# Transformer layer with latent attention, a convolution branch and expert-choice routed experts

A Trainium2 kernel in raw Bass, and a series of changes to it. Each change is traced through the code, then its result is given.

The kernel runs one layer over 512 sample tokens and 128 prompt tokens, held as five tiles of 128 rows: modulated norm, latent attention with a convolution branch, output projection, a router, 16 experts and a final norm. Each engine has its own instruction stream, and only the named semaphores order one stream against another. The router ends with row indices in `idxc` and weights in `gates`, announced by `sel_sb` at 2, while the scalar engine stores the residual to `acc_d` and the normed rows to `hn_d`. For each expert the Pool engine gathers rows into `xg`, the tensor engine runs three matmul groups with the Silu and products done by the scalar and vector engines, the scalar engine writes `yw`, and Pool scatters `yw` into `acc_d` with an accumulating DMA. The sync engine streams expert weights into six slots and, after `scat` reaches `16 * E`, reloads `acc_d` for the final norm.

## The kernel

This version passes the check below. Parts that the changes do not touch are left out, as marked.

~~~python
from contextlib import ExitStack
import concourse.bass as bass
from concourse import mybir
F32 = mybir.dt.float32
U32 = mybir.dt.uint32
ALU = mybir.AluOpType
ACT = mybir.ActivationFunctionType
AX = mybir.AxisListType.X
P = 128
D = 1024
KD = D // P
NS, NP = 512, 128
NT = NS + NP
TT = NT // P
CTX = 256
NK = CTX + NT
KS = CTX + NS
H, DN, DR, DV = 8, 64, 32, 64
DQK = DN + DR
QR, KR, CC, W = 768, 256, 512, 31
QC, KC, CT = QR // P, KR // P, CC // P
GRID = 64
E, F = 16, 1024
CS, CP = 2 * NS // E, 2 * NP // E
C = CS + CP
EPS = 1e-6
PAD = (W - 1) // 2
GW = PAD + NS + PAD + NP + PAD
CW = NS + PAD + NP
CP0 = NS + PAD
V_C, V_CCTX, V_AG, V_FG, V_QG, V_KG, V_CB, V_LG, V_LB, V_BM = 0, 8, 16, 24, 32, 38, 40, 44, 48, 52
VR = V_BM + 48
NMOD = 6
HALF = 12
SLOT = 4 * F
SLOTS = 6
def layer(nc, x_prompt, x_sample, cache_ckv, cache_krope, c, c_ctx, w_mod, b_mod, attn_norm_g, w_in,
# ... lines 38 to 40 left out
    with ctx:
        def sb(name, n, dt=F32):
            return ctx.enter_context(nc.sbuf_tensor(name, [P, n], dt))
        def sem(name):
            return ctx.enter_context(nc.semaphore(name))
# ... lines 46 to 48 left out
        V = ring[:, 4608:4608 + 7 * 512].rearrange("p (t n) -> p t n", t=7)
# ... lines 50 to 57 left out
        QT = xr[:, :].rearrange("p (h n) -> p h n", h=H)
# ... lines 59 to 66 left out
        PT = hr[:, 0:1536].rearrange("p (b n) -> p b n", b=2)
        On = hr[:, 1536:4096].rearrange("p (t n) -> p t n", t=TT)
        xn2 = hr[:, 0:2048].rearrange("p (b n) -> p b n", b=2)
        gtmp = hr[:, 2048:3072].rearrange("p (b n) -> p b n", b=2)
        h2T = hr[:, 3072:5120].rearrange("p (b k n) -> p b k n", b=2, k=KD)
# ... lines 72 to 95 left out
        cact = sb("cond_silu", 16)[:, :].rearrange("p (g k) -> p g k", g=2)
        modc = sb("modulation", 96)[:, :].rearrange("p (m g) -> p m g", g=2)
        A1 = sb("scale1", 16)[:, :].rearrange("p (k g) -> p k g", g=2)
        A2 = sb("scale2", 16)[:, :].rearrange("p (k g) -> p k g", g=2)
        ss = sb("sum_squares", 8)
        rs = sb("rstd", 8)
        rq = sb("rstd_q", 8)
        mx = sb("row_max", 2)
        nb = sb("exp_bias", 2)
        psm = sb("exp_sum", 2)
        rin = sb("exp_sum_inv", 2)
        wr = sb("w_router", KD * E)[:, :].rearrange("p (k n) -> p k n", k=KD)
        aff = sb("affinity", 2 * E)[:, :].rearrange("p (b n) -> p b n", b=2)
        affn = sb("affinity_n", 2 * E)[:, :].rearrange("p (b n) -> p b n", b=2)
        sm = sb("router_stats", 8)
        idxf = sb("choice_f", E)
        idxc = sb("choice", E, U32)
        gates = sb("gates", E)
        flag = sb("flag", 1)
        xg = wkr[:, 0:D]
        yw = wkr[:, D:2 * D]
        xsT = gvr[:, 0:KD * C].rearrange("p (k n) -> p k n", k=KD)
        eh = gvr[:, 640:640 + KD * C].rearrange("p (k n) -> p k n", k=KD)
        esil = gvr[:, 1280:1280 + KD * C].rearrange("p (k n) -> p k n", k=KD)
        A2f = gvr[:, 1920:1920 + KD * C].rearrange("p (k n) -> p k n", k=KD)
        S2f = ckr[:, 0:KD * C].rearrange("p (k n) -> p k n", k=KD)
        G2f = ckr[:, 640:640 + KD * C].rearrange("p (k n) -> p k n", k=KD)
        yT = wikr[:, 0:KD * C].rearrange("p (k n) -> p k n", k=KD)
        xmod = wikr[:, 640:640 + KD * C].rearrange("p (k n) -> p k n", k=KD)
        fgb = wikr[:, 1280:1280 + D]
        affT = kr[0:E, 0:NT]
        topv = ckr[0:E, 1280:1280 + C]
        topi = ckr[0:E, 1360:1360 + C].bitcast(U32)
        topf = ckr[0:E, 1440:1440 + C]
        diag = ckr[:, 1520:1520 + 256].rearrange("p (b n) -> p b n", b=2)
        ost = wikr[:, 1536:1536 + 288]
        ps = ctx.enter_context(nc.psum_tensor("ps", [P, 8 * 512], F32))
        def bank(b, lo=0, hi=512, p=P, p0=0):
            return ps[p0:p, b * 512 + lo:b * 512 + hi]
        acc_d = nc.dram_tensor("residual", [NT, D], F32, kind="Internal").ap()
        hn_d = nc.dram_tensor("normed", [NT, D], F32, kind="Internal").ap()
        names = """ld_small ld_cache ld_x0 ld_x1 ld_x2 ld_x3 ld_x4 ld_glu ld_winq ld_winkv ld_wkv ld_wq ld_wout
        ld_router ld_fg vecT_ps vecT_sb cact_ok sqx rstdx_s rstdx xn_ok mod_ps mod1 mod2 a1_ok hT_ps hTa hTd
        tr_ctx ctx_sb glu_pad glu_mul conv_ops conv_done pj ev sq_ok qst kvs kvs_r kvr ckv_ok rotk krt kT_rope
        rk_step wq_ok rotq rq_step rope_a ln_mean ln_d ln_sq ln_var ln_s ln_r ln_n ln_out qs_s qs_r qu_done
        nk_ps nk_sb out_kv diag_ok g1_ps g1_sb s_ps smax nb_ok exp_ok t_ps pta ptd pv_ps rin_ok o_ok at_ps ata atd
        op_ps g1m x1_ok x1sq x1s x1r x1n out_x1 out_hn0 out_hn1 out_hn2 out_hn3 out_hn4 xt_ps h2a h2d lg_ps lmax lexp lrec affn_ok aff_ps affT_ok
        topk sel sel_ps sel_sb full_ok sm_free a2_ok
        gath xt2_ps xm1 xs_ok a_ps u_ps sil h_ok y_ps yT_ok yt_ps yw_ok yw_free scat
        ld_acc0 ld_acc1 ld_acc2 ld_acc3 ld_acc4 fsq fsr frec fin_ok out_y gcol_ok""".split()
        s = {n: sem(n) for n in names}
        wmod_ld = [sem(f"wmod_ld{j}") for j in range(4)]
        slot_ld = [sem(f"slot_ld{j}") for j in range(SLOTS)]
        block = ctx.enter_context(nc.Block())
        wmod_v = w_mod[0].rearrange("(k p) n -> p k n", p=P)
        win_v = w_in[0].rearrange("(k p) n -> p k n", p=P)
        wm_buf = [wm_a, wm_c, wm_h, wm_a] + [[wm_c, wm_x, wm_a][j % 3] for j in range(8)]
        wm_sem = [0, 1, 2, 0] + [[1, 3, 0][j % 3] for j in range(8)]
        wm_cnt = [16 * (wm_sem[:j + 1].count(wm_sem[j])) for j in range(HALF)]
        wm_prev = [max([i for i in range(j) if wm_sem[i] == wm_sem[j]], default=None) for j in range(HALF)]
        def rope_units(u):
            return 4 * (u // 5) + min(u % 5, 4)
        @block.sync
        def _(sp):
            def load_mod(j):
                if wm_prev[j] is not None:
                    sp.wait_ge(s["mod_ps"], wm_prev[j] + 1)
                sp.dma_start(wm_buf[j], wmod_v[:, :, 512 * j:512 * j + 512]).then_inc(wmod_ld[wm_sem[j]], 16)
            def load_heads(dst, src, chunks, a, b, done):
                for k in range(chunks):
                    rows = src[0, k * P:(k + 1) * P, :].rearrange("p (h f) -> p h f", h=H)
                    for lo, w, col in ((0, a, 0), (a, b, H * a)):
                        sp.dma_start(dst[:, k, col:col + H * w].rearrange("p (h f) -> p h f", h=H),
                                     rows[:, :, lo:lo + w]).then_inc(done, 16)
# ... lines 170 to 193 left out
            def slots(e, wait):
                for n in range(SLOTS):
                    w = [w_gate, w_gate, w_up, w_up, w_down, w_down][n]
                    wait(n)
                    dst = ring[:, n * SLOT:(n + 1) * SLOT].rearrange("p (k n) -> p k n", k=4)
                    src = w[0, e].rearrange("(k p) n -> p k n", p=P) if isinstance(e, int) else \
                        w[0, bass.ds(e, 1)].rearrange("o (k p) n -> p (o k) n", p=P)
                    sp.dma_start(dst, src[:, 4 * (n % 2):4 * (n % 2) + 4, :]).then_inc(slot_ld[n], 16)
            def wait_first(n):
                if n == 0:
                    sp.wait_ge(s["pv_ps"], H * TT)
                if n == 4:
                    sp.wait_ge(s["op_ps"], TT)
            slots(0, wait_first)
            with sp.Fori(1, E) as e:
                slots(e, lambda n: sp.wait_ge(s[["a_ps", "u_ps", "y_ps"][n // 2]], e))
            sp.wait_ge(s["scat"], 16 * E)
            for t in range(TT):
                sp.dma_start(x[:, t, :], acc_d[t * P:(t + 1) * P, :]).then_inc(s[f"ld_acc{t}"], 16)
            for t in range(TT):
                sp.wait_ge(s["fin_ok"], t + 1)
# ... lines 215 to 219 left out
        def _(pe):
# ... lines 221 to 259 left out
            def q_stat(i):
                pe.wait_ge(s["sq_ok"], i + 1)
                if i == 0:
                    pe.wait_ge(s["ctx_sb"], 1)
                for t in range(TT):
                    last = mm(bank(4, t, t + 1), sq[:, i % 3, t * P:(t + 1) * P], ones[:, 0:1],
                              start=(i == 0 and t == 0), stop=(i == QC - 1), skip_group_check=True)
                last.then_inc(s["qst"], 1)
            for i in range(17):
# ... lines 269 to 276 left out
                for lo, hi, b in ((0, NS, 2 * (i % 2)), (NS, NT, 2 * (i % 2) + 1)):
                    for k in range(KD):
# ... lines 279 to 283 left out
                        else:
                            M = P if i < 16 else DR
# ... lines 286 to 359 left out
            def scores(u):
                h, t = divmod(u, TT)
                if u >= 2:
                    pe.wait_ge(s["exp_ok"], u - 1)
                b = 2 * (u % 2)
                q = QT[0:DQK, h, t * P:(t + 1) * P]
                if t < 4:
                    mm(bank(b), q, kT[0:DQK, h, 0:512], start=True, stop=True)
                    mm(bank(b + 1, 0, KS - 512), q, kT[0:DQK, h, 512:KS], start=True, stop=True).then_inc(s["s_ps"], 1)
                else:
                    mm(bank(b, 0, NP), q, kT[0:DQK, h, KS:NK], start=True, stop=True).then_inc(s["s_ps"], 1)
# ... lines 371 to 406 left out
            def out_proj(i):
                t = order[i]
                if i >= 2:
                    pe.wait_ge(s["g1m"], 2 * (i - 1))
                for n in range(2):
                    for k in [4, 5, 6, 7, 0, 1, 2, 3]:
                        o = CP0 if t == 4 else t * P
                        m = mixA[:, k, t * P:(t + 1) * P] if k < 4 else mixC[:, k - 4, o:o + P]
                        last = mm(bank(2 * (i % 2) + n), m, wout[:, k, n * 512:(n + 1) * 512],
                                  start=(k == 4), stop=(k == 3))
                last.then_inc(s["op_ps"], 1)
            def x_to_features(i):
                pe.wait_ge(s["x1n"], i + 1)
                if i >= 1:
                    pe.wait_ge(s["h2a"], 4 * i)
                    pe.wait_ge(s["h2d"], 4 * i)
                for k in range(KD):
                    last = tr(bank(4 + k // 4, (k % 4) * P, (k % 4 + 1) * P), xn2[:, i % 2, k * P:(k + 1) * P], ident)
                last.then_inc(s["xt_ps"], 1)
            def router(i):
                pe.wait_ge(s["h2a"], 4 * (i + 1))
                pe.wait_ge(s["h2d"], 4 * (i + 1))
                if i >= 1:
                    pe.wait_ge(s["lexp"], i)
                for k in range(KD):
                    last = mm(bank(6, 0, E), h2T[:, i % 2, k, :], wr[:, k, :], start=(k == 0), stop=(k == KD - 1))
                last.then_inc(s["lg_ps"], 1)
            def aff_transpose(i):
                pe.wait_ge(s["affn_ok"], i + 1)
                if i >= 1:
                    pe.wait_ge(s["affT_ok"], i)
                tr(bank(7, 0, P, E), affn[:, i % 2, :], ident).then_inc(s["aff_ps"], 1)
            pe.wait_ge(s["ata"], 2)
            pe.wait_ge(s["atd"], 2)
# ... lines 441 to 459 left out
            tr(bank(5, E, 2 * E, C), topv, ident[0:E, 0:E]).then_inc(s["sel_ps"], 1)
            pe.wait_ge(s["sel_sb"], 2)
            with pe.Fori(0, E) as e:
                pe.wait_ge(s["gath"], e * 16 + 16)
                for k in range(KD):
                    last = tr(bank(6 + k // 4, (k % 4) * C, (k % 4 + 1) * C), xg[0:C, k * P:(k + 1) * P],
                              ident[0:C, 0:C])
                last.then_inc(s["xt2_ps"], 1)
                pe.wait_ge(s["xs_ok"], e + 1)
                for m, (b0, done) in enumerate(((0, s["a_ps"]), (2, s["u_ps"]), (4, s["y_ps"]))):
                    if m == 2:
                        pe.wait_ge(s["h_ok"], e + 1)
                    pe.wait_ge(slot_ld[2 * m], e * 16 + 16)
                    pe.wait_ge(slot_ld[2 * m + 1], e * 16 + 16)
# ... lines 474 to 479 left out
                    last.then_inc(done, 1)
                pe.wait_ge(s["yT_ok"], e + 1)
                for k in range(KD):
                    last = tr(bank(6 + k // 4, (k % 4) * P, (k % 4 + 1) * P, C), yT[:, k, :], ident)
                last.then_inc(s["yt_ps"], 1)
                pe.wait_ge(s["yw_ok"], e + 1)
        @block.scalar
        def _(act):
            A = nc.scalar.activation
# ... lines 489 to 505 left out
            act.wait_ge(s["gcol_ok"], 1)
            A(rs[:, 0:TT], ss[:, 0:TT], ACT.Sqrt, scale=1.0 / D, bias=ss[:, 5:6]).then_inc(s["rstdx_s"], 1)
            act.wait_ge(s["a1_ok"], 1)
            for k in range(0, KD, 2):
# ... lines 510 to 513 left out
            for i in range(17):
# ... lines 515 to 522 left out
                elif i < 8:
# ... lines 524 to 526 left out
                    A(gluv[:, cc, PAD:PAD + NS], bank(b), ACT.Copy)
                    A(gluv[:, cc, 2 * PAD + NS:2 * PAD + NT], bank(b + 1, 0, NP), ACT.Copy).then_inc(s["ev"], 1)
                elif i < 14:
                    A(qlat[:, i - 8, 0:NS], bank(b), ACT.Copy)
                    A(qlat[:, i - 8, NS:NT], bank(b + 1, 0, NP), ACT.Copy).then_inc(s["ev"], 1)
                elif i < 16:
                    A(ckvT[:, i - 14, CTX:KS], bank(b), ACT.Copy)
                    A(ckvT[:, i - 14, KS:NK], bank(b + 1, 0, NP), ACT.Copy).then_inc(s["ev"], 1)
                else:
                    A(kr[0:DR, CTX:KS], bank(b, 0, 512, DR), ACT.Copy)
                    A(kr[0:DR, KS:NK], bank(b + 1, 0, NP, DR), ACT.Copy).then_inc(s["ev"], 1)
            act.wait_ge(s["qst"], QC)
            A(rq[:, 0:TT], bank(4, 0, TT), ACT.Sqrt, scale=1.0 / QR, bias=ss[:, 5:6]).then_inc(s["qs_s"], 1)
            act.wait_ge(s["kvs"], 1)
            A(sq[:, 2, 0:NS], bank(5), ACT.Sqrt, scale=1.0 / KR, bias=ss[:, 5:6]).then_inc(s["kvs_r"], 1)
            A(sq[:, 2, NS:NT], bank(6, 0, NP), ACT.Sqrt, scale=1.0 / KR, bias=ss[:, 5:6]).then_inc(s["kvs_r"], 1)
            for i in range(6):
                b = 2 * ((17 + i) % 2)
# ... lines 545 to 555 left out
            for i in range(4):
                b = 2 * ((23 + i) % 2)
                act.wait_ge(s["pj"], 24 + i)
                for a in range(2):
                    A(kT[0:DN, 2 * i + a, 0:512], bank(b, 0, 512, DN * (a + 1), DN * a), ACT.Copy)
                    last = A(kT[0:DN, 2 * i + a, 512:NK], bank(b + 1, 0, NK - 512, DN * (a + 1), DN * a), ACT.Copy)
                last.then_inc(s["ev"], 1)
            act.wait_ge(s["ln_var"], 1)
            A(rv[:, 0:NS], bank(5), ACT.Sqrt, scale=1.0 / CC, bias=ss[:, 5:6]).then_inc(s["ln_s"], 1)
            A(rv[:, NS:CW], bank(6, 0, CW - NS), ACT.Sqrt, scale=1.0 / CC, bias=ss[:, 5:6]).then_inc(s["ln_s"], 1)
            for r in range(2):
                act.wait_ge(s["rq_step"], 3 * (r + 1))
                for j in range(4):
                    A(QT[DN:DQK, 4 * r + j, :], qr[DR * j:DR * (j + 1), r, :], ACT.Copy).then_inc(s["rope_a"], 1)
            for t in range(7):
                act.wait_ge(s["pj"], 28 + t)
                A(V[:, t, :], bank(2 * ((27 + t) % 2)), ACT.Copy).then_inc(s["ev"], 1)
            for k in range(CT):
                act.wait_ge(s["ln_n"], k + 1)
                for lo, hi in ((0, NS), (CP0, CW)):
                    A(mixC[:, k, lo:hi], mixC[:, k, lo:hi], ACT.Silu, scale=vec[:, V_LG + k:V_LG + k + 1],
                      bias=vec[:, V_LB + k:V_LB + k + 1]).then_inc(s["ln_out"], 1)
            for n in range(4):
                b = [5, 6, 4, 7][n]
                act.wait_ge(s["g1_ps"], 4 * (n + 1))
                A(g1b[:, n // 2, (n % 2) * 512:(n % 2 + 1) * 512], bank(b), ACT.Copy).then_inc(s["g1_sb"], 1)
            def exps(u):
                h, t = divmod(u, TT)
                n = KS if t < 4 else NP
                act.wait_ge(s["nb_ok"], u + 1)
                if u >= 2:
                    act.wait_ge(s["t_ps"], u - 1)
                    act.wait_ge(s["rin_ok"], u - 1)
                b = 2 * (u % 2)
                A(Pb[:, u % 2, 0:n], bank(b, 0, n), ACT.Exp, scale=rq[:, t:t + 1], bias=nb[:, u % 2:u % 2 + 1],
                  accum_out=psm[:, u % 2:u % 2 + 1]).then_inc(s["exp_ok"], 1)
            exps(0)
            for u in range(H * TT):
                if u + 1 < H * TT:
                    exps(u + 1)
                act.wait_ge(s["t_ps"], u + 1)
                if u >= 2:
                    act.wait_ge(s["pv_ps"], u - 1)
                n = 512 if u % TT < 4 else NP
                A(PT[:, u % 2, 0:n], bank(4, 0, n), ACT.Copy).then_inc(s["pta"], 1)
            for k in (0, 2):
                act.wait_ge(s["at_ps"], k + 1)
                A(mixA[:, k, 0:NS], bank(0), ACT.Copy)
                A(mixA[:, k, NS:NT], bank(1, 0, NP), ACT.Copy).then_inc(s["ata"], 1)
            order = [4, 0, 1, 2, 3]
            def norm(i):
                t = order[i]
                act.wait_ge(s["x1_ok"], 2 * (i + 1))
                A(g1b_junk, x[:, t, :], ACT.Square, accum_out=ss[:, t:t + 1]).then_inc(s["x1sq"], 1)
                act.wait_ge(s["x1sq"], i + 1)
                A(rs[:, t:t + 1], ss[:, t:t + 1], ACT.Sqrt, scale=1.0 / D, bias=ss[:, 5:6]).then_inc(s["x1s"], 1)
                act.dma_start(acc_d[t * P:(t + 1) * P, :], x[:, t, :]).then_inc(s["out_x1"], 16)
                act.wait_ge(s["x1n"], i + 1)
                act.dma_start(hn_d[t * P:(t + 1) * P, :], xn2[:, i % 2, :]).then_inc(s[f"out_hn{i}"], 16)
            def h2(i):
                g = 1 if order[i] == 4 else 0
                act.wait_ge(s["xt_ps"], i + 1)
                if i >= 2:
                    act.wait_ge(s["lg_ps"], i - 1)
                for k in range(4):
                    A(h2T[:, i % 2, k, :], bank(4, k * P, (k + 1) * P), ACT.Identity, scale=A2[:, k, g:g + 1],
                      bias=modc[:, 24 + k, g:g + 1]).then_inc(s["h2a"], 1)
            def rexp(i):
                act.wait_ge(s["lmax"], i + 1)
                if i >= 2:
                    act.wait_ge(s["affn_ok"], i - 1)
                A(aff[:, i % 2, :], bank(6, 0, E), ACT.Exp, bias=sm[:, i % 2:i % 2 + 1],
                  accum_out=sm[:, 2 + i % 2:3 + i % 2]).then_inc(s["lexp"], 1)
            g1b_junk = qlr[:, 2 * D:2 * D + D]
            for i in range(TT):
                norm(i)
                if i >= 1:
                    h2(i - 1)
                if i >= 2:
                    rexp(i - 2)
            rexp(3)
            h2(4)
            rexp(4)
            act.wait_ge(s["sel_sb"], 2)
            with act.Fori(0, E) as e:
                act.wait_ge(s["a_ps"], e + 1)
                A(esil.rearrange("p (b f) n -> p b (f n)", b=2), ps[:, 0:1024].rearrange("p (b n) -> p b n", b=2)[:, :, 0:4 * C],
                  ACT.Silu).then_inc(s["sil"], 1)
                act.wait_ge(s["yt_ps"], e + 1)
                act.wait_ge(s["yw_free"], e + 1)
                A(yw[0:C, :], ps[0:C, 6 * 512:8 * 512], ACT.Copy, scale=gates[0:C, bass.ds(e, 1)]).then_inc(s["yw_ok"], 1)
            for t in range(TT):
                act.wait_ge(s[f"ld_acc{t}"], 16)
                A(g1b_junk, x[:, t, :], ACT.Square, accum_out=ss[:, t:t + 1]).then_inc(s["fsq"], 1)
                act.wait_ge(s["fsq"], t + 1)
                A(rs[:, t:t + 1], ss[:, t:t + 1], ACT.Sqrt, scale=1.0 / D, bias=ss[:, 5:6]).then_inc(s["fsr"], 1)
        @block.vector
        def _(dve):
            v = nc.vector
            v.memset(ss[:, 5:6], EPS).then_inc(s["gcol_ok"], 1)
            dve.wait_ge(s["vecT_ps"], 1)
            v.tensor_copy(vec[:, :], bank(7, 128, 128 + VR)).then_inc(s["vecT_sb"], 1)
            v.tensor_copy(cw, bank(6, 256, 256 + CT * W).rearrange("p (c w) -> p c w", c=CT)).then_inc(s["vecT_sb"], 1)
            dve.wait_ge(s["tr_ctx"], 1)
            v.tensor_copy(kr[0:DR, 0:CTX], bank(4, 0, CTX, DR)).then_inc(s["ctx_sb"], 1)
            v.tensor_copy(ckvT[:, :, 0:CTX], bank(5).rearrange("p (k n) -> p k n", k=KC)).then_inc(s["ctx_sb"], 1)
            dve.wait_ge(s["rstdx_s"], 1)
            v.reciprocal(rs[:, 0:TT], rs[:, 0:TT]).then_inc(s["rstdx"], 1)
            dve.wait_ge(s["rstdx"], 1)
            for t in range(TT):
                v.tensor_scalar(x[:, t, :], x[:, t, :], rs[:, t:t + 1], None, ALU.mult).then_inc(s["xn_ok"], 1)
            dve.wait_ge(s["mod_ps"], 4)
            v.tensor_tensor(modc[:, 0:16, :], bank(7, 0, 32).rearrange("p (m g) -> p m g", g=2),
# ... lines 669 to 700 left out
            dve.wait_ge(s["qs_r"], 1)
            v.tensor_scalar(rq[:, 0:TT], rq[:, 0:TT], float(DQK) ** -0.5, None, ALU.mult).then_inc(s["qs_r"], 1)
            dve.wait_ge(s["kvs_r"], 2)
            v.reciprocal(sq[:, 2, :], sq[:, 2, :]).then_inc(s["kvr"], 1)
# ... lines 705 to 744 left out
            def maxima(u):
                t = u % TT
                n = KS if t < 4 else NP
                dve.wait_ge(s["s_ps"], u + 1)
                if u >= 2:
                    dve.wait_ge(s["exp_ok"], u - 1)
                v.reduce_max(mx[:, u % 2:u % 2 + 1], bank(2 * (u % 2), 0, n), AX).then_inc(s["smax"], 1)
                dve.wait_ge(s["smax"], u + 1)
                v.tensor_scalar(nb[:, u % 2:u % 2 + 1], mx[:, u % 2:u % 2 + 1], rq[:, t:t + 1], -1.0,
                                ALU.mult, ALU.mult).then_inc(s["nb_ok"], 1)
            def output(u):
                h, t = divmod(u, TT)
                dve.wait_ge(s["pv_ps"], u + 1)
                dve.wait_ge(s["rin_ok"], u + 1)
                v.tensor_scalar(On[:, t, h * DV:(h + 1) * DV], bank(6 + u % 2, 0, DV), rin[:, u % 2:u % 2 + 1], None,
                                ALU.mult).then_inc(s["o_ok"], 1)
            dve.wait_ge(s["qs_r"], 2)
# ... lines 762 to 783 left out
            def residual(i):
                t = order[i]
                g = 1 if t == 4 else 0
                dve.wait_ge(s["op_ps"], i + 1)
                dve.wait_ge(s[f"ld_x{t}"], 32)
                for n in range(2):
                    c = slice(n * 512, (n + 1) * 512)
                    if i >= 1:
                        dve.wait_ge(s["x1_ok"], 2 * i)
                    v.tensor_tensor(gtmp[:, n, :], bank(2 * (i % 2) + n), g1b[:, g, c], ALU.mult).then_inc(s["g1m"], 1)
                for n in range(2):
                    c = slice(n * 512, (n + 1) * 512)
                    dve.wait_ge(s["g1m"], 2 * i + n + 1)
                    v.tensor_tensor(x[:, t, c], x[:, t, c], gtmp[:, n, :], ALU.add).then_inc(s["x1_ok"], 1)
                dve.wait_ge(s["x1s"], i + 1)
                v.reciprocal(rs[:, t:t + 1], rs[:, t:t + 1]).then_inc(s["x1r"], 1)
                dve.wait_ge(s["x1r"], i + 1)
                if i >= 2:
                    dve.wait_ge(s["xt_ps"], i - 1)
                    dve.wait_ge(s[f"out_hn{i - 2}"], 16)
                dve.wait_ge(s["x1_ok"], 2 * (i + 1))
                v.tensor_scalar(xn2[:, i % 2, :], x[:, t, :], rs[:, t:t + 1], None, ALU.mult).then_inc(s["x1n"], 1)
            def h2(i):
                g = 1 if order[i] == 4 else 0
                dve.wait_ge(s["xt_ps"], i + 1)
                if i >= 2:
                    dve.wait_ge(s["lg_ps"], i - 1)
                for k in range(4, KD):
                    v.tensor_scalar(h2T[:, i % 2, k, :], bank(5, (k - 4) * P, (k - 3) * P), A2[:, k, g:g + 1],
                                    modc[:, 24 + k, g:g + 1], ALU.mult, ALU.add).then_inc(s["h2d"], 1)
            def softmax_in(i):
                dve.wait_ge(s["lg_ps"], i + 1)
                if i >= 2:
                    dve.wait_ge(s["lexp"], i - 1)
                v.tensor_reduce(sm[:, i % 2:i % 2 + 1], bank(6, 0, E), AX, ALU.max, negate=True).then_inc(s["lmax"], 1)
            def softmax_out(i):
                dve.wait_ge(s["lexp"], i + 1)
                v.reciprocal(sm[:, 4 + i % 2:5 + i % 2], sm[:, 2 + i % 2:3 + i % 2]).then_inc(s["lrec"], 1)
                dve.wait_ge(s["lrec"], i + 1)
                if i >= 2:
                    dve.wait_ge(s["aff_ps"], i - 1)
                v.tensor_scalar(affn[:, i % 2, :], aff[:, i % 2, :], sm[:, 4 + i % 2:5 + i % 2], None,
                                ALU.mult).then_inc(s["affn_ok"], 1)
            def aff_out(i):
                t = order[i]
                dve.wait_ge(s["aff_ps"], i + 1)
                v.tensor_copy(affT[:, t * P:(t + 1) * P], bank(7, 0, P, E)).then_inc(s["affT_ok"], 1)
            top = [0]
            def choose(src, o, rounds):
                for r in range(rounds):
                    best = topv[:, o + 8 * r:o + 8 * r + 8]
                    v.max(best, src).then_inc(s["topk"], 1)
                    dve.wait_ge(s["topk"], top[0] + 1)
                    v.max_index(topi[:, o + 8 * r:o + 8 * r + 8], best, src).then_inc(s["topk"], 1)
                    dve.wait_ge(s["topk"], top[0] + 2)
                    v.match_replace(src, best, src, -1.0).then_inc(s["topk"], 1)
                    dve.wait_ge(s["topk"], top[0] + 3)
                    top[0] += 3
            dve.wait_ge(s["a2_ok"], 1)
            for i in range(TT):
# ... lines 844 to 851 left out
                if i == 3:
                    dve.wait_ge(s["affT_ok"], 1)
                    choose(affT[:, NS:NT], CS, CP // 8)
            softmax_in(3)
# ... lines 856 to 861 left out
            aff_out(4)
            dve.wait_ge(s["affT_ok"], TT)
            choose(affT[:, 0:NS], 0, CS // 8)
            v.tensor_copy(topf[:, 0:CS], topi[:, 0:CS]).then_inc(s["sel"], 1)
            v.tensor_scalar(topf[:, CS:C], topi[:, CS:C], float(NS), None, ALU.add).then_inc(s["sel"], 1)
            dve.wait_ge(s["sel_ps"], 1)
            v.tensor_copy(idxc[0:C, :], bank(5, 0, E, C)).then_inc(s["sel_sb"], 1)
            v.tensor_copy(gates[0:C, :], bank(5, E, 2 * E, C)).then_inc(s["sel_sb"], 1)
            def two(b):
                return ps[:, b * 512:(b + 2) * 512].rearrange("p (b n) -> p b n", b=2)[:, :, 0:4 * C]
            def half(t):
                return t.rearrange("p (b f) n -> p b (f n)", b=2)
            dve.wait_ge(s["full_ok"], 6)
            with dve.Fori(0, E) as e:
                dve.wait_ge(s["xt2_ps"], e + 1)
                v.tensor_tensor(half(xmod), two(6), half(A2f), ALU.mult).then_inc(s["xm1"], 1)
                dve.wait_ge(s["xm1"], e + 1)
                v.tensor_tensor(xsT, xmod, S2f, ALU.add).then_inc(s["xs_ok"], 1)
                dve.wait_ge(s["sil"], e + 1)
                dve.wait_ge(s["u_ps"], e + 1)
                v.tensor_tensor(half(eh), two(2), half(esil), ALU.mult).then_inc(s["h_ok"], 1)
                dve.wait_ge(s["y_ps"], e + 1)
                v.tensor_tensor(half(yT), two(4), half(G2f), ALU.mult).then_inc(s["yT_ok"], 1)
            dve.wait_ge(s["ld_fg"], 16)
            for t in range(TT):
# ... lines 887 to 892 left out
        def _(pool):
            g_ = nc.gpsimd
            for o, n in ((0, PAD), (PAD + NS, PAD), (2 * PAD + NT, PAD)):
                last = g_.memset(gluv[:, :, o:o + n], 0.0)
            last.then_inc(s["glu_pad"], 1)
            for cc in range(CT):
                pool.wait_ge(s["ev"], 2 * cc + 2)
                g_.tensor_tensor(gluv[:, cc, PAD:PAD + NS], gluv[:, cc, PAD:PAD + NS], sq[:, cc % 2, 0:NS], ALU.mult)
                o = 2 * PAD + NS
                g_.tensor_tensor(gluv[:, cc, o:o + NP], gluv[:, cc, o:o + NP], sq[:, cc % 2, NS:NT],
                                 ALU.mult).then_inc(s["glu_mul"], 1)
            pool.wait_ge(s["glu_mul"], CT)
            for i in range(QC + KC):
                pool.wait_ge(s["ev"], 9 + i)
                if 3 <= i < QC:
                    pool.wait_ge(s["qst"], i - 2)
                if i >= QC:
                    pool.wait_ge(s["qst"], QC)
                src = qlat[:, i, :] if i < QC else ckvT[:, i - QC, CTX:NK]
                g_.tensor_tensor(sq[:, i % 3, :], src, src, ALU.mult).then_inc(s["sq_ok"], 1)
                if i == 2:
                    pool.wait_ge(s["ld_wq"], 32 * QC)
                    for k in range(QC):
                        last = g_.tensor_scalar(wq[:, k, :], wq[:, k, :], vec[:, V_QG + k:V_QG + k + 1], None,
                                                ALU.mult)
                    last.then_inc(s["wq_ok"], 1)
            for k in range(CT):
                pool.wait_ge(s["ln_d"], k + 1)
                g_.tensor_tensor(dsq[:, k, :], mixC[:, k, :], mixC[:, k, :], ALU.mult).then_inc(s["ln_sq"], 1)
            pool.wait_ge(s["nk_sb"], 1)
            pool.dma_start(new_ckv[0, 0], ost[:, 0:KR]).then_inc(s["out_kv"], 16)
            pool.dma_start(new_krope[0, 0], ost[:, KR:KR + DR]).then_inc(s["out_kv"], 16)
            for n in range(16):
                if n >= 2:
                    pool.wait_ge(s["g1_ps"], n - 1)
                g, k = divmod(n, KD)
                g_.tensor_scalar(diag[:, n % 2, :], ident, modc[:, 16 + k, g:g + 1], None, ALU.mult).then_inc(s["diag_ok"], 1)
            pool.wait_ge(s["at_ps"], 4)
            pool.wait_ge(s["a2_ok"], 1)
            for dst, src in ((A2f, A2), (S2f, modc[:, 24:32, :]), (G2f, modc[:, 40:48, :])):
                for g, lo, hi in ((0, 0, CS), (1, CS, C)):
                    g_.tensor_copy(dst[:, :, lo:hi], src[:, :, g:g + 1].broadcast_to([P, KD, hi - lo])).then_inc(s["full_ok"], 1)
            pool.wait_ge(s["out_kv"], 32)
            pool.dma_start(fgb, final_norm_g.rearrange("(o n) -> o n", o=1).broadcast_to([P, D])).then_inc(s["ld_fg"], 16)
            def scatter(e):
                pool.wait_ge(s["yw_ok"], e + 1)
                g_.indirect_dma_start(acc_d, bass.IndirectOffsetOnAxis(ap=idxc[0:C, e:e + 1], axis=0), yw[0:C, :], None,
                                      compute_op=ALU.add).then_inc(s["scat"], 16)
                pool.wait_ge(s["scat"], 16 * (e + 1))
                g_.memset(flag[:, :], 0.0).then_inc(s["yw_free"], 1)
            pool.wait_ge(s["sel_sb"], 2)
            for i in range(TT):
                pool.wait_ge(s[f"out_hn{i}"], 16)
            pool.wait_ge(s["out_x1"], 16 * TT)
            g_.memset(flag[:, :], 0.0).then_inc(s["yw_free"], 1)
            for e in range(E):
                if e >= 1:
                    pool.wait_ge(s["xt2_ps"], e)
                g_.indirect_dma_start(xg[0:C, :], None, hn_d, bass.IndirectOffsetOnAxis(ap=idxc[0:C, e:e + 1], axis=0)).then_inc(s["gath"], 16)
                if e >= 1:
                    scatter(e - 1)
            scatter(E - 1)
_INS = ["x_prompt", "x_sample", "cache_ckv", "cache_krope", "c", "c_ctx", "w_mod", "b_mod", "attn_norm_g", "w_in",
        "q_norm_g", "w_q_up", "kv_norm_g", "w_kv_up", "conv_w", "conv_b", "conv_ln_g", "conv_ln_b", "w_out",
        "ffn_norm_g", "w_router", "w_gate", "w_up", "w_down", "final_norm_g"]
_OUTS = [(1, 128, 1024), (1, 512, 1024), (1, 1, 128, 256), (1, 1, 128, 32)]
def _tables():
    import numpy as _np
    t = _np.zeros((128, 1408), _np.float32)
    t[:, 0:128] = _np.eye(128)
    t[:, 128:256] = 1.0
    for m in range(128):
        if m % 16 < 8:
            t[m + 8, 256 + m] = -1.0
        else:
            t[m - 8, 256 + m] = 1.0
    inv = (1.0 / (_np.float32(10000.0) ** (_np.arange(0, 16, 2, dtype=_np.float32) / _np.float32(16)))).astype(_np.float32)
    pos = _np.arange(512)
    f = _np.arange(128) % 32
    where = _np.where(f[:, None] < 16, pos[None, :] // 64, pos[None, :] % 64).astype(_np.float32)
    ang = (where * inv[f % 8][:, None]).astype(_np.float32)
    t[:, 384:896] = _np.cos(ang)
    t[:, 896:1408] = _np.sin(ang)
    return t
def kernel(**inputs):
    import numpy as _np
    import concourse.bacc as _bacc
    from concourse import mybir as _mybir
    from concourse.bass_utils import run_bass_kernel_spmd as _run
    nc = _bacc.Bacc("TRN2", target_bir_lowering=False, num_devices=1, dynamic_dma_scratch_size=4096)
    arrays, args = {}, []
    for name in _INS:
        a = _np.ascontiguousarray(inputs[name])
        arrays[f"in_{name}_dram"] = a
        args.append(nc.dram_tensor(f"in_{name}_dram", a.shape, _mybir.dt.from_np(a.dtype), kind="ExternalInput").ap())
    arrays["in_tables_dram"] = _tables()
    args.append(nc.dram_tensor("in_tables_dram", (128, 1408), _mybir.dt.float32, kind="ExternalInput").ap())
    for i, shape in enumerate(_OUTS):
        args.append(nc.dram_tensor(f"out_{i}_dram", shape, _mybir.dt.float32, kind="ExternalOutput").ap())
# ... lines 992 to 995 left out
~~~

## The check

Each version is built for the chip and then run in the instruction-level simulator with its race detector on. The run must end, and the outputs must be finite and agree with the reference within bounds. A version can fail by a data race (a PSUM bank conflict among them), a semaphore race, a deadlock, NaN or inf, wrong values, a read of memory that it has not written, or a refusal by the build. The simulator fills memory that was never written with NaN and refuses most reads of bytes that still belong to an earlier tile.

## Change 1, to the kernel above

~~~diff
--- before.py
+++ after.py
@@ -111,7 +111,6 @@
         idxf = sb("choice_f", E)
         idxc = sb("choice", E, U32)
         gates = sb("gates", E)
-        flag = sb("flag", 1)
         xg = wkr[:, 0:D]
         yw = wkr[:, D:2 * D]
         xsT = gvr[:, 0:KD * C].rearrange("p (k n) -> p k n", k=KD)
@@ -141,7 +140,7 @@
         nk_ps nk_sb out_kv diag_ok g1_ps g1_sb s_ps smax nb_ok exp_ok t_ps pta ptd pv_ps rin_ok o_ok at_ps ata atd
         op_ps g1m x1_ok x1sq x1s x1r x1n out_x1 out_hn0 out_hn1 out_hn2 out_hn3 out_hn4 xt_ps h2a h2d lg_ps lmax lexp lrec affn_ok aff_ps affT_ok
         topk sel sel_ps sel_sb full_ok sm_free a2_ok
-        gath xt2_ps xm1 xs_ok a_ps u_ps sil h_ok y_ps yT_ok yt_ps yw_ok yw_free scat
+        gath xt2_ps xm1 xs_ok a_ps u_ps sil h_ok y_ps yT_ok yt_ps yw_ok scat
         ld_acc0 ld_acc1 ld_acc2 ld_acc3 ld_acc4 fsq fsr frec fin_ok out_y gcol_ok""".split()
         s = {n: sem(n) for n in names}
         wmod_ld = [sem(f"wmod_ld{j}") for j in range(4)]
@@ -636,13 +635,13 @@
             rexp(3)
             h2(4)
             rexp(4)
-            act.wait_ge(s["sel_sb"], 2)
             with act.Fori(0, E) as e:
                 act.wait_ge(s["a_ps"], e + 1)
+                act.wait_ge(s["h_ok"], e)
                 A(esil.rearrange("p (b f) n -> p b (f n)", b=2), ps[:, 0:1024].rearrange("p (b n) -> p b n", b=2)[:, :, 0:4 * C],
                   ACT.Silu).then_inc(s["sil"], 1)
                 act.wait_ge(s["yt_ps"], e + 1)
-                act.wait_ge(s["yw_free"], e + 1)
+                act.wait_ge(s["scat"], e * 16)
                 A(yw[0:C, :], ps[0:C, 6 * 512:8 * 512], ACT.Copy, scale=gates[0:C, bass.ds(e, 1)]).then_inc(s["yw_ok"], 1)
             for t in range(TT):
                 act.wait_ge(s[f"ld_acc{t}"], 16)
@@ -936,15 +935,14 @@
             pool.dma_start(fgb, final_norm_g.rearrange("(o n) -> o n", o=1).broadcast_to([P, D])).then_inc(s["ld_fg"], 16)
             def scatter(e):
                 pool.wait_ge(s["yw_ok"], e + 1)
+                if e >= 1:
+                    pool.wait_ge(s["scat"], 16 * e)
                 g_.indirect_dma_start(acc_d, bass.IndirectOffsetOnAxis(ap=idxc[0:C, e:e + 1], axis=0), yw[0:C, :], None,
                                       compute_op=ALU.add).then_inc(s["scat"], 16)
-                pool.wait_ge(s["scat"], 16 * (e + 1))
-                g_.memset(flag[:, :], 0.0).then_inc(s["yw_free"], 1)
             pool.wait_ge(s["sel_sb"], 2)
             for i in range(TT):
                 pool.wait_ge(s[f"out_hn{i}"], 16)
             pool.wait_ge(s["out_x1"], 16 * TT)
-            g_.memset(flag[:, :], 0.0).then_inc(s["yw_free"], 1)
             for e in range(E):
                 if e >= 1:
                     pool.wait_ge(s["xt2_ps"], e)
~~~

The change drops `flag` and `yw_free`, gates the `yw` copy and each later scatter on `scat`, and swaps the scalar engine's `sel_sb` wait before its expert loop for one on `h_ok` inside it. Two things are to be checked: whether the write of `gates` is ordered before the `yw` copy reads it, and whether every write of `yw` follows the end of the scatter that read its previous contents.

`gates` is written by the second of the two vector copies that each add 1 to `sel_sb`, so the value 2 means that both have completed. The tensor engine stands at `pe.wait_ge(s["sel_sb"], 2)` before its expert loop, and only matmuls inside that loop raise `a_ps`. The scalar engine opens every iteration with `act.wait_ge(s["a_ps"], e + 1)`, so its read of `gates` lies behind the write. The new `h_ok` wait asks for `e`, which vector iteration `e - 1` supplies from the previous Silu.

Scatter `e` adds 16 to `scat` and is issued only after `pool.wait_ge(s["yw_ok"], e + 1)`, which copy `e` raises. While the scalar engine waits for `e * 16` before copy `e`, only scatters 0 to `e - 1` can have been issued, and together they supply exactly that count. It is reached only when each has delivered its full 16; at `e = 0` there is no earlier scatter. Every overwrite of `yw` follows the end of its last reader, and 16 scatters bring `scat` to the 256 that the sync engine awaits.

Verdict: it passes the check.

Result: the version passed the check.

## Change 2, on top of change 1

~~~diff
--- before.py
+++ after.py
@@ -635,9 +635,9 @@
             rexp(3)
             h2(4)
             rexp(4)
+            act.wait_ge(s["sel_sb"], 2)
             with act.Fori(0, E) as e:
                 act.wait_ge(s["a_ps"], e + 1)
-                act.wait_ge(s["h_ok"], e)
                 A(esil.rearrange("p (b f) n -> p b (f n)", b=2), ps[:, 0:1024].rearrange("p (b n) -> p b n", b=2)[:, :, 0:4 * C],
                   ACT.Silu).then_inc(s["sil"], 1)
                 act.wait_ge(s["yt_ps"], e + 1)
~~~

The change puts the scalar engine's `sel_sb` wait back in front of its expert loop and removes the `h_ok` wait inside that loop. Two things are to be checked: whether the vector engine's read of `esil` for one expert is ordered before the Silu that overwrites it for the next, and whether `sel_sb` reaches 2 without needing anything the scalar engine issues after that wait.

The vector engine reads `esil` in `v.tensor_tensor(half(eh), two(2), half(esil), ALU.mult)`, whose completion raises `h_ok` to `e + 1`. The tensor engine waits for that value before its third matmul group, which raises `y_ps`; the vector engine answers with `yT_ok`, and the tensor engine waits for `yT_ok` at `e + 1` before the transposes that raise `yt_ps`. The scalar engine passes `act.wait_ge(s["yt_ps"], e + 1)` inside iteration `e`, ahead of the Silu of iteration `e + 1`. The read of `esil` therefore ends before the next write, without a direct wait on `h_ok`.

After the `sel_sb` wait the scalar engine raises `sil`, `yw_ok`, `fsq` and `fsr`. The vector engine awaits `sil` after both copies that raise `sel_sb`; the tensor and Pool engines await `yw_ok` after their own `sel_sb` waits; the last two belong to the final norm. Row selection needs `aff_out(4)`, behind it `affn_ok` at 5, and behind that `lexp` at 5. The fifth `lexp` comes from `rexp(4)`, issued just before the wait, so `sel_sb` reaches 2.

Verdict: it passes the check.

Result: the version passed the check.

## Change 3, on top of change 1

~~~diff
--- before.py
+++ after.py
@@ -111,6 +111,9 @@
         idxf = sb("choice_f", E)
         idxc = sb("choice", E, U32)
         gates = sb("gates", E)
+        col_g = sb("gather_rows", 1, U32)
+        col_s = sb("scatter_rows", 1, U32)
+        col_w = sb("row_gates", 1)
         xg = wkr[:, 0:D]
         yw = wkr[:, D:2 * D]
         xsT = gvr[:, 0:KD * C].rearrange("p (k n) -> p k n", k=KD)
@@ -138,9 +141,9 @@
         tr_ctx ctx_sb glu_pad glu_mul conv_ops conv_done pj ev sq_ok qst kvs kvs_r kvr ckv_ok rotk krt kT_rope
         rk_step wq_ok rotq rq_step rope_a ln_mean ln_d ln_sq ln_var ln_s ln_r ln_n ln_out qs_s qs_r qu_done
         nk_ps nk_sb out_kv diag_ok g1_ps g1_sb s_ps smax nb_ok exp_ok t_ps pta ptd pv_ps rin_ok o_ok at_ps ata atd
-        op_ps g1m x1_ok x1sq x1s x1r x1n out_x1 out_hn0 out_hn1 out_hn2 out_hn3 out_hn4 xt_ps h2a h2d lg_ps lmax lexp lrec affn_ok aff_ps affT_ok
+        op_ps g1m x1_ok x1sq x1s x1r x1n out_x1 out_hn xt_ps h2a h2d lg_ps lmax lexp lrec affn_ok aff_ps affT_ok
         topk sel sel_ps sel_sb full_ok sm_free a2_ok
-        gath xt2_ps xm1 xs_ok a_ps u_ps sil h_ok y_ps yT_ok yt_ps yw_ok scat
+        col_ok gath xt2_ps xm1 xs_ok a_ps u_ps sil h_ok y_ps yT_ok yt_ps yw_ok scat
         ld_acc0 ld_acc1 ld_acc2 ld_acc3 ld_acc4 fsq fsr frec fin_ok out_y gcol_ok""".split()
         s = {n: sem(n) for n in names}
         wmod_ld = [sem(f"wmod_ld{j}") for j in range(4)]
@@ -610,7 +613,7 @@
                 A(rs[:, t:t + 1], ss[:, t:t + 1], ACT.Sqrt, scale=1.0 / D, bias=ss[:, 5:6]).then_inc(s["x1s"], 1)
                 act.dma_start(acc_d[t * P:(t + 1) * P, :], x[:, t, :]).then_inc(s["out_x1"], 16)
                 act.wait_ge(s["x1n"], i + 1)
-                act.dma_start(hn_d[t * P:(t + 1) * P, :], xn2[:, i % 2, :]).then_inc(s[f"out_hn{i}"], 16)
+                act.dma_start(hn_d[t * P:(t + 1) * P, :], xn2[:, i % 2, :]).then_inc(s["out_hn"], 16)
             def h2(i):
                 g = 1 if order[i] == 4 else 0
                 act.wait_ge(s["xt_ps"], i + 1)
@@ -641,8 +644,9 @@
                 A(esil.rearrange("p (b f) n -> p b (f n)", b=2), ps[:, 0:1024].rearrange("p (b n) -> p b n", b=2)[:, :, 0:4 * C],
                   ACT.Silu).then_inc(s["sil"], 1)
                 act.wait_ge(s["yt_ps"], e + 1)
+                act.wait_ge(s["gath"], e * 16 + 16)
                 act.wait_ge(s["scat"], e * 16)
-                A(yw[0:C, :], ps[0:C, 6 * 512:8 * 512], ACT.Copy, scale=gates[0:C, bass.ds(e, 1)]).then_inc(s["yw_ok"], 1)
+                A(yw[0:C, :], ps[0:C, 6 * 512:8 * 512], ACT.Copy, scale=col_w[0:C, 0:1]).then_inc(s["yw_ok"], 1)
             for t in range(TT):
                 act.wait_ge(s[f"ld_acc{t}"], 16)
                 A(g1b_junk, x[:, t, :], ACT.Square, accum_out=ss[:, t:t + 1]).then_inc(s["fsq"], 1)
@@ -799,7 +803,7 @@
                 dve.wait_ge(s["x1r"], i + 1)
                 if i >= 2:
                     dve.wait_ge(s["xt_ps"], i - 1)
-                    dve.wait_ge(s[f"out_hn{i - 2}"], 16)
+                    dve.wait_ge(s["out_hn"], 16 * (i - 1))
                 dve.wait_ge(s["x1_ok"], 2 * (i + 1))
                 v.tensor_scalar(xn2[:, i % 2, :], x[:, t, :], rs[:, t:t + 1], None, ALU.mult).then_inc(s["x1n"], 1)
             def h2(i):
@@ -933,23 +937,21 @@
                     g_.tensor_copy(dst[:, :, lo:hi], src[:, :, g:g + 1].broadcast_to([P, KD, hi - lo])).then_inc(s["full_ok"], 1)
             pool.wait_ge(s["out_kv"], 32)
             pool.dma_start(fgb, final_norm_g.rearrange("(o n) -> o n", o=1).broadcast_to([P, D])).then_inc(s["ld_fg"], 16)
-            def scatter(e):
+            pool.wait_ge(s["sel_sb"], 2)
+            pool.wait_ge(s["out_hn"], 16 * TT)
+            pool.wait_ge(s["out_x1"], 16 * TT)
+            with pool.Fori(0, E) as e:
+                pool.wait_ge(s["xt2_ps"], e)
+                pool.wait_ge(s["yw_ok"], e)
+                g_.tensor_copy(col_g[0:C, :], idxc[0:C, bass.ds(e, 1)])
+                g_.tensor_copy(col_w[0:C, :], gates[0:C, bass.ds(e, 1)]).then_inc(s["col_ok"], 1)
+                pool.wait_ge(s["col_ok"], e + 1)
+                g_.indirect_dma_start(xg[0:C, :], None, hn_d, bass.IndirectOffsetOnAxis(ap=col_g[0:C, 0:1], axis=0)).then_inc(s["gath"], 16)
                 pool.wait_ge(s["yw_ok"], e + 1)
-                if e >= 1:
-                    pool.wait_ge(s["scat"], 16 * e)
-                g_.indirect_dma_start(acc_d, bass.IndirectOffsetOnAxis(ap=idxc[0:C, e:e + 1], axis=0), yw[0:C, :], None,
+                pool.wait_ge(s["scat"], e * 16)
+                g_.indirect_dma_start(acc_d, bass.IndirectOffsetOnAxis(ap=col_g[0:C, 0:1], axis=0), yw[0:C, :], None,
                                       compute_op=ALU.add).then_inc(s["scat"], 16)
-            pool.wait_ge(s["sel_sb"], 2)
-            for i in range(TT):
-                pool.wait_ge(s[f"out_hn{i}"], 16)
-            pool.wait_ge(s["out_x1"], 16 * TT)
-            for e in range(E):
-                if e >= 1:
-                    pool.wait_ge(s["xt2_ps"], e)
-                g_.indirect_dma_start(xg[0:C, :], None, hn_d, bass.IndirectOffsetOnAxis(ap=idxc[0:C, e:e + 1], axis=0)).then_inc(s["gath"], 16)
-                if e >= 1:
-                    scatter(e - 1)
-            scatter(E - 1)
+                pool.wait_ge(s["scat"], e * 16 + 16)
 _INS = ["x_prompt", "x_sample", "cache_ckv", "cache_krope", "c", "c_ctx", "w_mod", "b_mod", "attn_norm_g", "w_in",
         "q_norm_g", "w_q_up", "kv_norm_g", "w_kv_up", "conv_w", "conv_b", "conv_ln_g", "conv_ln_b", "w_out",
         "ffn_norm_g", "w_router", "w_gate", "w_up", "w_down", "final_norm_g"]
~~~

The change rolls the Pool engine's expert code into a `Fori`, copies each expert's column into `col_g` and `col_w`, and merges the five `out_hn` semaphores into one. Two things are to be checked: whether `col_g` and `col_w` are written before and kept until every use, and whether `out_hn` at `16 * (i - 1)` proves that the store from the `xn2` half about to be overwritten has finished.

Pool copies a column of `idxc` into `col_g`, then one of `gates` into `col_w`, and the second copy raises `col_ok`. Each Q7 core finishes its share of the first copy before it starts the second, so `col_ok` at `e + 1` covers both. The gather follows that wait, and the scalar engine reads `col_w` behind `gath` at `e * 16 + 16`. The next rewrite follows `xt2_ps` and `yw_ok` at `e + 1` and the finished scatter. The columns hold.

Store `i` in `norm(i)` reads `xn2[:, i % 2, :]` and adds 16 to `out_hn`. In `residual(2)` the vector engine first passes `x1s` at 3, raised in `norm(2)` after the scalar engine issued stores 0 and 1, so both can be in flight, offering 32. The Trainium skill's page "DMA: Bandwidth & Descriptors" says a DMA's engines finish independently and that two DMAs sharing a semaphore can fill each other's count. Eight engines that have posted for both stores make 16 while eight have posted for neither. The wait for `16 * (i - 1)`, here 16, then passes while store 0 still reads the half that `residual(2)` overwrites.

Verdict: it fails with a semaphore race.

Result: the version failed with a semaphore race.

~~~text
SemaphoreRace: DVE (I-3884) waits for semaphore $189 out_hn >= 16, which can be met by Activation (I-2852) (incremented it to 16) and also by Activation (I-2859) (incremented it to 32): on hardware the wait may pass after either.
~~~

## Change 4, on top of change 1

This one passes the check and is taken as given; a later change starts from it.

~~~diff
--- before.py
+++ after.py
@@ -111,6 +111,9 @@
         idxf = sb("choice_f", E)
         idxc = sb("choice", E, U32)
         gates = sb("gates", E)
+        col_g = sb("gather_rows", 1, U32)
+        col_s = sb("scatter_rows", 1, U32)
+        col_w = sb("row_gates", 1)
         xg = wkr[:, 0:D]
         yw = wkr[:, D:2 * D]
         xsT = gvr[:, 0:KD * C].rearrange("p (k n) -> p k n", k=KD)
@@ -635,6 +638,7 @@
             rexp(3)
             h2(4)
             rexp(4)
+            act.wait_ge(s["sel_sb"], 2)
             with act.Fori(0, E) as e:
                 act.wait_ge(s["a_ps"], e + 1)
                 act.wait_ge(s["h_ok"], e)
~~~

## Change 5, on top of change 1

~~~diff
--- before.py
+++ after.py
@@ -138,7 +138,7 @@
         tr_ctx ctx_sb glu_pad glu_mul conv_ops conv_done pj ev sq_ok qst kvs kvs_r kvr ckv_ok rotk krt kT_rope
         rk_step wq_ok rotq rq_step rope_a ln_mean ln_d ln_sq ln_var ln_s ln_r ln_n ln_out qs_s qs_r qu_done
         nk_ps nk_sb out_kv diag_ok g1_ps g1_sb s_ps smax nb_ok exp_ok t_ps pta ptd pv_ps rin_ok o_ok at_ps ata atd
-        op_ps g1m x1_ok x1sq x1s x1r x1n out_x1 out_hn0 out_hn1 out_hn2 out_hn3 out_hn4 xt_ps h2a h2d lg_ps lmax lexp lrec affn_ok aff_ps affT_ok
+        op_ps g1m x1_ok x1sq x1s x1r x1n out_x1 out_hn xt_ps h2a h2d lg_ps lmax lexp lrec affn_ok aff_ps affT_ok
         topk sel sel_ps sel_sb full_ok sm_free a2_ok
         gath xt2_ps xm1 xs_ok a_ps u_ps sil h_ok y_ps yT_ok yt_ps yw_ok scat
         ld_acc0 ld_acc1 ld_acc2 ld_acc3 ld_acc4 fsq fsr frec fin_ok out_y gcol_ok""".split()
@@ -610,7 +610,7 @@
                 A(rs[:, t:t + 1], ss[:, t:t + 1], ACT.Sqrt, scale=1.0 / D, bias=ss[:, 5:6]).then_inc(s["x1s"], 1)
                 act.dma_start(acc_d[t * P:(t + 1) * P, :], x[:, t, :]).then_inc(s["out_x1"], 16)
                 act.wait_ge(s["x1n"], i + 1)
-                act.dma_start(hn_d[t * P:(t + 1) * P, :], xn2[:, i % 2, :]).then_inc(s[f"out_hn{i}"], 16)
+                act.dma_start(hn_d[t * P:(t + 1) * P, :], xn2[:, i % 2, :]).then_inc(s["out_hn"], 16)
             def h2(i):
                 g = 1 if order[i] == 4 else 0
                 act.wait_ge(s["xt_ps"], i + 1)
@@ -635,6 +635,7 @@
             rexp(3)
             h2(4)
             rexp(4)
+            act.wait_ge(s["sel_sb"], 2)
             with act.Fori(0, E) as e:
                 act.wait_ge(s["a_ps"], e + 1)
                 act.wait_ge(s["h_ok"], e)
@@ -799,7 +800,7 @@
                 dve.wait_ge(s["x1r"], i + 1)
                 if i >= 2:
                     dve.wait_ge(s["xt_ps"], i - 1)
-                    dve.wait_ge(s[f"out_hn{i - 2}"], 16)
+                    dve.wait_ge(s["out_hn"], 16 * (i - 1))
                 dve.wait_ge(s["x1_ok"], 2 * (i + 1))
                 v.tensor_scalar(xn2[:, i % 2, :], x[:, t, :], rs[:, t:t + 1], None, ALU.mult).then_inc(s["x1n"], 1)
             def h2(i):
@@ -940,8 +941,7 @@
                 g_.indirect_dma_start(acc_d, bass.IndirectOffsetOnAxis(ap=idxc[0:C, e:e + 1], axis=0), yw[0:C, :], None,
                                       compute_op=ALU.add).then_inc(s["scat"], 16)
             pool.wait_ge(s["sel_sb"], 2)
-            for i in range(TT):
-                pool.wait_ge(s[f"out_hn{i}"], 16)
+            pool.wait_ge(s["out_hn"], 16 * TT)
             pool.wait_ge(s["out_x1"], 16 * TT)
             for e in range(E):
                 if e >= 1:
~~~

The change replaces the five semaphores `out_hn0` to `out_hn4` with one counting `out_hn`, and adds a scalar-engine wait on `sel_sb` before the expert loop. Two things are to be checked: whether `out_hn` at `16 * TT` proves all of `hn_d` written before the first gather, and whether `out_hn` at `16 * (i - 1)` in `residual` proves the store of `norm(i - 2)` from `xn2` complete.

Five stores in `norm` each add 16 to `out_hn`, 80 in all, and no sixth store shares the semaphore. `pool.wait_ge(s["out_hn"], 16 * TT)` asks for 80, the whole supply, so it passes only when every store to `hn_d` has landed. It stands ahead of the first gather, so the gathers read finished rows.

The wait in `residual(i)` asks for part of the supply. At `i = 2` it is `16 * (i - 1)`, which is 16, and is meant to show that store 0 has left `xn2[:, 0, :]`. Just before it the vector engine has passed `x1s` at 3, which comes from `norm(2)`, and the scalar engine issued the stores of `norm(0)` and `norm(1)` ahead of that. Two stores of 128 partitions, each spread over 16 DMA engines, can then be feeding one count. By the Trainium skill's page "DMA: Bandwidth & Descriptors", those engines finish independently, and a later DMA's early completions can fill an earlier one's count. With some engines done with both stores and others with neither, 16 can be reached while store 0 still reads, and `residual(2)` overwrites its source.

Verdict: it fails with a semaphore race.

Result: the version failed with a semaphore race.

~~~text
SemaphoreRace: DVE (I-3886) waits for semaphore $189 out_hn >= 16, which can be met by Activation (I-2852) (incremented it to 16) and also by Activation (I-2859) (incremented it to 32): on hardware the wait may pass after either.
~~~

## Change 6, to the kernel above

~~~diff
--- before.py
+++ after.py
@@ -944,7 +944,6 @@
             for i in range(TT):
                 pool.wait_ge(s[f"out_hn{i}"], 16)
             pool.wait_ge(s["out_x1"], 16 * TT)
-            g_.memset(flag[:, :], 0.0).then_inc(s["yw_free"], 1)
             for e in range(E):
                 if e >= 1:
                     pool.wait_ge(s["xt2_ps"], e)
~~~

The change removes the Pool engine's `memset` of `flag` that incremented `yw_free` ahead of the expert loop. Two things are to be checked: whether `yw_free` reaches the `e + 1` that the scalar engine awaits before each `yw` copy, and whether the remaining waits order the stores to `hn_d` and `acc_d` before the gathers and scatters that use those buffers.

With the `memset` ahead of the loop gone, the only instruction that raises `yw_free` is the `memset` at the end of `scatter(e)`. At `e = 0` the scalar engine stands at `act.wait_ge(s["yw_free"], e + 1)`, needing 1 while the count is 0. The first increment belongs to `scatter(0)`, which begins with `pool.wait_ge(s["yw_ok"], e + 1)`, needing `yw_ok` at 1. That increment is attached to the `yw` copy, directly behind the scalar engine's wait. Scalar waits for Pool and Pool waits for scalar, with both counts at 0.

The second place holds as far as it is reached. Pool still waits for 16 on each of `out_hn0` to `out_hn4` and for `16 * TT` on `out_x1` before its first gather, so gathers 0 and 1 read finished rows; no scatter is ever issued.

The rest stop behind the circle. The tensor engine ends iteration 0 at `pe.wait_ge(s["yw_ok"], e + 1)`. The vector engine then lacks `xt2_ps` at 2, and the sync engine lacks `a_ps` at 2 for the third expert's weights. Nothing can move.

Verdict: it deadlocks.

Result: the version deadlocked.

~~~text
DeadlockException: Deadlock detected!
simulate(): machine quiescent with 7 timeline(s) still parked — deadlock:
  Core 0: ACT waits for PL, PL waits for ACT.
  The program has branches, so an instruction said to be still to come may never run.
  Core 0: ACT is stuck at I-4378 (FusedRegOps, just before kernel.py:646): yw_free (Sem223) is 0 and must be >= 1. PL I-4211 (Memset, kernel.py:942) would add 1, but comes 2 instructions after I-4208, where PL is stuck; 15 more instructions would add to it.
  Core 0: PL is stuck at I-4208 (RegisterMove, just before kernel.py:939): yw_ok (Sem222) is 0 and must be >= 1. ACT I-2938 (Activation, kernel.py:646) would add 1, but comes 1 instruction after I-4378, where ACT is stuck.
[cut]
~~~

## Change 7, on top of change 4

~~~diff
--- before.py
+++ after.py
@@ -141,9 +141,9 @@
         tr_ctx ctx_sb glu_pad glu_mul conv_ops conv_done pj ev sq_ok qst kvs kvs_r kvr ckv_ok rotk krt kT_rope
         rk_step wq_ok rotq rq_step rope_a ln_mean ln_d ln_sq ln_var ln_s ln_r ln_n ln_out qs_s qs_r qu_done
         nk_ps nk_sb out_kv diag_ok g1_ps g1_sb s_ps smax nb_ok exp_ok t_ps pta ptd pv_ps rin_ok o_ok at_ps ata atd
-        op_ps g1m x1_ok x1sq x1s x1r x1n out_x1 out_hn0 out_hn1 out_hn2 out_hn3 out_hn4 xt_ps h2a h2d lg_ps lmax lexp lrec affn_ok aff_ps affT_ok
+        op_ps g1m x1_ok x1sq x1s x1r x1n out_x1 out_hn xt_ps h2a h2d lg_ps lmax lexp lrec affn_ok aff_ps affT_ok
         topk sel sel_ps sel_sb full_ok sm_free a2_ok
-        gath xt2_ps xm1 xs_ok a_ps u_ps sil h_ok y_ps yT_ok yt_ps yw_ok scat
+        col_ok gath xt2_ps xm1 xs_ok a_ps u_ps sil h_ok y_ps yT_ok yt_ps yw_ok scat
         ld_acc0 ld_acc1 ld_acc2 ld_acc3 ld_acc4 fsq fsr frec fin_ok out_y gcol_ok""".split()
         s = {n: sem(n) for n in names}
         wmod_ld = [sem(f"wmod_ld{j}") for j in range(4)]
@@ -613,7 +613,7 @@
                 A(rs[:, t:t + 1], ss[:, t:t + 1], ACT.Sqrt, scale=1.0 / D, bias=ss[:, 5:6]).then_inc(s["x1s"], 1)
                 act.dma_start(acc_d[t * P:(t + 1) * P, :], x[:, t, :]).then_inc(s["out_x1"], 16)
                 act.wait_ge(s["x1n"], i + 1)
-                act.dma_start(hn_d[t * P:(t + 1) * P, :], xn2[:, i % 2, :]).then_inc(s[f"out_hn{i}"], 16)
+                act.dma_start(hn_d[t * P:(t + 1) * P, :], xn2[:, i % 2, :]).then_inc(s["out_hn"], 16)
             def h2(i):
                 g = 1 if order[i] == 4 else 0
                 act.wait_ge(s["xt_ps"], i + 1)
@@ -645,8 +645,9 @@
                 A(esil.rearrange("p (b f) n -> p b (f n)", b=2), ps[:, 0:1024].rearrange("p (b n) -> p b n", b=2)[:, :, 0:4 * C],
                   ACT.Silu).then_inc(s["sil"], 1)
                 act.wait_ge(s["yt_ps"], e + 1)
+                act.wait_ge(s["gath"], e * 16 + 16)
                 act.wait_ge(s["scat"], e * 16)
-                A(yw[0:C, :], ps[0:C, 6 * 512:8 * 512], ACT.Copy, scale=gates[0:C, bass.ds(e, 1)]).then_inc(s["yw_ok"], 1)
+                A(yw[0:C, :], ps[0:C, 6 * 512:8 * 512], ACT.Copy, scale=col_w[0:C, 0:1]).then_inc(s["yw_ok"], 1)
             for t in range(TT):
                 act.wait_ge(s[f"ld_acc{t}"], 16)
                 A(g1b_junk, x[:, t, :], ACT.Square, accum_out=ss[:, t:t + 1]).then_inc(s["fsq"], 1)
@@ -803,7 +804,7 @@
                 dve.wait_ge(s["x1r"], i + 1)
                 if i >= 2:
                     dve.wait_ge(s["xt_ps"], i - 1)
-                    dve.wait_ge(s[f"out_hn{i - 2}"], 16)
+                    dve.wait_ge(s["out_hn"], 16 * (i - 1))
                 dve.wait_ge(s["x1_ok"], 2 * (i + 1))
                 v.tensor_scalar(xn2[:, i % 2, :], x[:, t, :], rs[:, t:t + 1], None, ALU.mult).then_inc(s["x1n"], 1)
             def h2(i):
@@ -937,23 +938,24 @@
                     g_.tensor_copy(dst[:, :, lo:hi], src[:, :, g:g + 1].broadcast_to([P, KD, hi - lo])).then_inc(s["full_ok"], 1)
             pool.wait_ge(s["out_kv"], 32)
             pool.dma_start(fgb, final_norm_g.rearrange("(o n) -> o n", o=1).broadcast_to([P, D])).then_inc(s["ld_fg"], 16)
-            def scatter(e):
+            pool.wait_ge(s["sel_sb"], 2)
+            pool.wait_ge(s["out_hn"], 16 * TT)
+            pool.wait_ge(s["out_x1"], 16 * TT)
+            with pool.Fori(0, E) as e:
+                pool.wait_ge(s["xt2_ps"], e)
+                pool.wait_ge(s["yw_ok"], e)
+                pool.wait_ge(s["sel_sb"], 2)
+                g_.tensor_copy(col_g[0:C, :], idxc[0:C, bass.ds(e, 1)])
+                g_.tensor_copy(col_w[0:C, :], gates[0:C, bass.ds(e, 1)]).then_inc(s["col_ok"], 1)
+                pool.wait_ge(s["col_ok"], e + 1)
+                pool.wait_ge(s["out_hn"], 16 * TT)
+                g_.indirect_dma_start(xg[0:C, :], None, hn_d, bass.IndirectOffsetOnAxis(ap=col_g[0:C, 0:1], axis=0)).then_inc(s["gath"], 16)
                 pool.wait_ge(s["yw_ok"], e + 1)
-                if e >= 1:
-                    pool.wait_ge(s["scat"], 16 * e)
-                g_.indirect_dma_start(acc_d, bass.IndirectOffsetOnAxis(ap=idxc[0:C, e:e + 1], axis=0), yw[0:C, :], None,
+                pool.wait_ge(s["scat"], e * 16)
+                pool.wait_ge(s["out_x1"], 16 * TT)
+                g_.indirect_dma_start(acc_d, bass.IndirectOffsetOnAxis(ap=col_g[0:C, 0:1], axis=0), yw[0:C, :], None,
                                       compute_op=ALU.add).then_inc(s["scat"], 16)
-            pool.wait_ge(s["sel_sb"], 2)
-            for i in range(TT):
-                pool.wait_ge(s[f"out_hn{i}"], 16)
-            pool.wait_ge(s["out_x1"], 16 * TT)
-            for e in range(E):
-                if e >= 1:
-                    pool.wait_ge(s["xt2_ps"], e)
-                g_.indirect_dma_start(xg[0:C, :], None, hn_d, bass.IndirectOffsetOnAxis(ap=idxc[0:C, e:e + 1], axis=0)).then_inc(s["gath"], 16)
-                if e >= 1:
-                    scatter(e - 1)
-            scatter(E - 1)
+                pool.wait_ge(s["scat"], e * 16 + 16)
 _INS = ["x_prompt", "x_sample", "cache_ckv", "cache_krope", "c", "c_ctx", "w_mod", "b_mod", "attn_norm_g", "w_in",
         "q_norm_g", "w_q_up", "kv_norm_g", "w_kv_up", "conv_w", "conv_b", "conv_ln_g", "conv_ln_b", "w_out",
         "ffn_norm_g", "w_router", "w_gate", "w_up", "w_down", "final_norm_g"]
~~~

The change rolls the Pool engine's expert code into a `Fori` using `col_g` and `col_w`, repeats several waits inside it, and merges the `out_hn` semaphores into one. Two things are to be checked: whether `out_hn` at `16 * (i - 1)` proves the earlier store from the reused `xn2` half finished, and whether `col_g` and `col_w` hold expert `e`'s values throughout the gather, copy and scatter.

The stores in `norm(0)` and `norm(1)` read the two halves of `xn2`, and each now adds 16 to the one `out_hn`. `residual(2)` rewrites half 0, and its guard `16 * (i - 1)` is 16. Ahead of that guard it passes `x1s` at 3, which `norm(2)` raises after the scalar engine has issued both stores. Up to 32 increments can then be on their way, two from each of 16 DMA engines. The Trainium skill's page "DMA: Bandwidth & Descriptors" states that these engines finish independently and asks for one semaphore per in-flight slot, not one per stream. Engines that have finished both stores can lift the count to 16 while others are still reading for store 0. The guard passes and the vector engine overwrites `xn2[:, 0, :]` under that read. At `i = 3` the threshold 32 has the same gap.

`col_g` and `col_w` are copied before `col_ok` reaches `e + 1`, ahead of the gather, and the `yw` copy waits for `gath` at `e * 16 + 16`. Their rewrite waits for `yw_ok` at `e + 1` and the scatter's full 16, so they hold. The waits repeated inside the loop ask for final totals and do not mend the guard in `residual`.

Verdict: it fails with a semaphore race.

Result: the version failed with a semaphore race.

~~~text
SemaphoreRace: DVE (I-3885) waits for semaphore $189 out_hn >= 16, which can be met by Activation (I-2852) (incremented it to 16) and also by Activation (I-2859) (incremented it to 32): on hardware the wait may pass after either.
~~~

## Change 8, to the kernel above

~~~diff
--- before.py
+++ after.py
@@ -636,9 +636,9 @@
             rexp(3)
             h2(4)
             rexp(4)
-            act.wait_ge(s["sel_sb"], 2)
             with act.Fori(0, E) as e:
                 act.wait_ge(s["a_ps"], e + 1)
+                act.wait_ge(s["h_ok"], e)
                 A(esil.rearrange("p (b f) n -> p b (f n)", b=2), ps[:, 0:1024].rearrange("p (b n) -> p b n", b=2)[:, :, 0:4 * C],
                   ACT.Silu).then_inc(s["sil"], 1)
                 act.wait_ge(s["yt_ps"], e + 1)
~~~

The change removes the scalar engine's `sel_sb` wait before the expert loop and adds a wait for `h_ok` to reach `e` inside it, before the Silu. Two things are to be checked: whether the vector engine's write of `gates` is ordered before the `yw` copy that scales by it, and whether `h_ok` reaches `e` without needing the Silu that waits for it.

The vector engine writes `gates` in the second of the two copies that bring `sel_sb` to 2. The Pool engine passes `pool.wait_ge(s["sel_sb"], 2)` before the `memset` that first raises `yw_free`, and the scalar engine waits for `yw_free` at `e + 1` before every `yw` copy. A second path runs through the tensor engine, which waits for `sel_sb` at 2 before the loop whose matmuls raise `a_ps`, the scalar engine's first wait in each iteration. Both put the write of `gates` ahead of the read.

`h_ok` gains 1 in each vector iteration, so the value `e` is complete after iteration `e - 1`. That iteration needs `sil` and `u_ps` at `e`, and `sil` at `e` comes from the Silu of iteration `e - 1`, already issued. For `e = 0` the wait asks for 0. From `e = 1` on, the scalar engine has already passed `yt_ps` at `e`, and the tensor engine raised that only after its own wait for `h_ok` at `e`. The new wait never depends on the Silu behind it, and the loop runs its 16 trips.

Verdict: it passes the check.

Result: the version passed the check.
